# A change to a kernel

A Trainium2 kernel in Tile. Each change is traced through the code before it is run; then its result is given, and at the end why.

## The inputs

From the reference program:

~~~python
D_MODEL = 1024
BATCH = 1
SEQ = 1024
DEPTH = 1
DEC_BATCH = 8
DEC_SEQ = 1
PAST_LEN = 8192
PAGE_SIZE = 128
N_META = 16
D_MIX = D_MODEL
HG_WIDTH = D_MIX // 2
HG_HEAD_DIM = 128
HG_HEADS = HG_WIDTH // HG_HEAD_DIM
HG_CHUNK = 64
SSM_WIDTH = D_MIX - HG_WIDTH
SSM_HEAD_DIM = 64
SSM_HEADS = SSM_WIDTH // SSM_HEAD_DIM
SSM_GROUPS = 2
SSM_STATE = 128
SSM_CHUNK = 128
CONV_WIDTH = 4
CONV_DIM = SSM_WIDTH + 2 * SSM_GROUPS * SSM_STATE
D_FF = 2816
D_IN_PROJ = 4 * HG_WIDTH + SSM_WIDTH + CONV_DIM + SSM_HEADS
SPLITS = (HG_WIDTH, 2 * HG_WIDTH, 3 * HG_WIDTH, 4 * HG_WIDTH,
          4 * HG_WIDTH + SSM_WIDTH, 4 * HG_WIDTH + SSM_WIDTH + CONV_DIM)
EPS = 1e-6
kernel_name = 'hymba_hgrn2_mamba2_macaron_step'
_drawn_inputs = setup_inputs
def setup_inputs(seed: int = 0) -> dict:
    key = jax.random.key(seed)
    ks = jax.random.split(key, 32)
    f32 = jnp.float32
    def nrm(k, shape, scale):
        return scale * jax.random.normal(k, shape, f32)
    L = DEPTH
    dt0 = jnp.exp(jax.random.uniform(ks[20], (L, SSM_HEADS), f32, math.log(1e-3), math.log(1e-1)))
    return {
        'x_prompt': nrm(ks[0], (BATCH, SEQ, D_MODEL), 1.0),
        'x_sample': nrm(ks[1], (DEC_BATCH, DEC_SEQ, D_MODEL), 1.0),
        'state_hgrn': nrm(ks[2], (L, DEC_BATCH, HG_HEADS, HG_HEAD_DIM, HG_HEAD_DIM), 0.3),
        'state_ssm': nrm(ks[3], (L, DEC_BATCH, SSM_HEADS, SSM_HEAD_DIM, SSM_STATE), 0.1),
        'state_conv': nrm(ks[4], (L, DEC_BATCH, CONV_WIDTH - 1, CONV_DIM), 1.0),
        'meta_tokens': nrm(ks[5], (N_META, D_MODEL), 1.0),
        'lb_logits': nrm(ks[6], (L + 1, HG_WIDTH), 0.5),
        'norm_ffn1': 1.0 + nrm(ks[7], (L, D_MODEL), 0.02),
        'w_ffn1_gate': nrm(ks[8], (L, D_MODEL, D_FF), D_MODEL ** -0.5),
        'w_ffn1_up': nrm(ks[9], (L, D_MODEL, D_FF), D_MODEL ** -0.5),
        'w_ffn1_down': nrm(ks[10], (L, D_FF, D_MODEL), D_FF ** -0.5),
        'norm_mix': 1.0 + nrm(ks[11], (L, D_MODEL), 0.02),
        'w_in': nrm(ks[12], (L, D_MODEL, D_IN_PROJ), D_MODEL ** -0.5),
        'hg_norm': 1.0 + nrm(ks[13], (L, HG_WIDTH), 0.02),
        'conv_w': nrm(ks[14], (L, CONV_WIDTH, CONV_DIM), CONV_WIDTH ** -0.5),
        'conv_b': nrm(ks[15], (L, CONV_DIM), 0.01),
        'dt_bias': dt0 + jnp.log(-jnp.expm1(-dt0)),
        'a_log': jnp.log(jax.random.uniform(ks[21], (L, SSM_HEADS), f32, 1.0, 16.0)),
        'd_skip': 1.0 + nrm(ks[16], (L, SSM_HEADS), 0.1),
        'ssm_norm': 1.0 + nrm(ks[17], (L, SSM_WIDTH), 0.02),
        'w_out': nrm(ks[18], (L, D_MIX, D_MODEL), D_MIX ** -0.5),
        'norm_ffn2': 1.0 + nrm(ks[19], (L, D_MODEL), 0.02),
        'w_ffn2_gate': nrm(ks[22], (L, D_MODEL, D_FF), D_MODEL ** -0.5),
        'w_ffn2_up': nrm(ks[23], (L, D_MODEL, D_FF), D_MODEL ** -0.5),
        'w_ffn2_down': nrm(ks[24], (L, D_FF, D_MODEL), D_FF ** -0.5),
        'norm_final': 1.0 + nrm(ks[25], (D_MODEL,), 0.02),
    }
def setup_inputs(seed=0):
    import zlib
    import numpy as np
    out = dict(_drawn_inputs(seed))
    spreads = {}
    factors = {'norm_ffn1': 4.262,
     'hg_norm': 8.0,
     'conv_b': 4.043,
     'ssm_norm': 5.452,
     'norm_ffn2': 8.0,
     'norm_final': 2.804}
    for name, (base, spread) in spreads.items():
        noise = np.random.default_rng([zlib.crc32(name.encode()), seed]).standard_normal(out[name].shape)
        drawn = base * np.exp(spread * noise) if base else spread * noise
        out[name] = __import__('jax').numpy.asarray(drawn.astype(out[name].dtype))
    for name, factor in factors.items():
        out[name] = (out[name] * factor).astype(out[name].dtype)
    return out
~~~

## The kernel

This version passes the check below. Parts that the changes do not touch are left out, as marked.

~~~python
import math
from contextlib import ExitStack
import concourse.bass as bass
import concourse.tile as tile
from concourse import mybir
from concourse.masks import make_identity
from concourse._compat import with_exitstack
F32 = mybir.dt.float32
F32R = mybir.dt.float32r
U8 = mybir.dt.uint8
AF = mybir.ActivationFunctionType
ALU = mybir.AluOpType
PSUM = bass.MemoryType.PSUM
DRAM = bass.MemoryType.DRAM
P = 128
D = 1024
KT = D // P
NM = 16
SEQ = 1024
TP = NM + SEQ
NS = 8
T = TP + NS
DFF = 2816
EPS = 1e-6
CHUNKS = [(0, 350), (350, 350), (700, 348)]
CW = 350
SW = 1056
NH = 4
SLOTS = {"x": 16, "u": 12, "s": 8}
NC = 9
CT = [(128 * c, 128) for c in range(8)] + [(1024, 16)]
LEVELS = [1, 2, 4, 8, 16, 32, 64]
C_Q, C_F, C_I, C_G, C_Z, C_X, C_DT = 0, 512, 1024, 1536, 2048, 2560, 3584
class Pack:
    def __init__(self, K, tag="s"):
        self.K = K
        self.tag = tag
        self.left = 0
    def tile(self, shape, dt=F32):
        n = 1
        for s in shape[1:]:
            n *= s
        if n > self.left:
            self.cur = self.K.slot(self.tag)
            self.left = SW
        t = self.cur[: shape[0], SW - self.left : SW - self.left + n]
        self.left -= n
        if len(shape) == 3:
            t = t.rearrange("p (a b) -> p a b", a=shape[1])
        elif len(shape) == 4:
            t = t.rearrange("p (a b c) -> p a b c", a=shape[1], b=shape[2])
        return t
class Core:
    def __init__(self, ctx, tc):
# ... lines 55 to 57 left out
        self.const = ent(tc.tile_pool(name="const", bufs=1))
        self.wraw = ent(tc.tile_pool(name="wraw", bufs=3))
        self.wsp = ent(tc.tile_pool(name="wsp", bufs=3))
        self.tmp = ent(tc.tile_pool(name="tmp", bufs=2))
        self.sml = ent(tc.tile_pool(name="sml", bufs=2))
        self.acc = ent(tc.tile_pool(name="acc", bufs=4, space=PSUM))
        self.mis = ent(tc.tile_pool(name="mis", bufs=4, space=PSUM))
        self.dram = ent(tc.tile_pool(name="dr", bufs=1, space=DRAM))
        self.big = ent(tc.tile_pool(name="big", bufs=1))
        self.n = 0
    def uid(self, s):
        self.n += 1
        return f"{s}_{self.n}"
    def slot(self, tag, w=SW, dt=F32):
        t = self.big.tile([P, SW], dt, tag=tag, name=self.uid(tag), bufs=SLOTS[tag])
        return t[:, :w]
    def t(self, w=CW, tag="t", bufs=7):
        t = self.tmp.tile([P, CW], F32, tag=tag, name=self.uid(tag), bufs=bufs)
        return t[:, :w]
    def psum(self):
        return self.acc.tile([P, 512], F32, tag="acc", name=self.uid("acc"))
    def psm(self):
        return self.mis.tile([P, 512], F32, tag="mis", name=self.uid("mis"))
    def pack(self, tag="s"):
        return Pack(self, tag)
    def weights(self, ap):
        nk, nc_ = ap.shape[1], ap.shape[2]
        raw = self.wraw.tile([P, 1024], F32, tag="raw", name=self.uid("raw"))
        src = raw.rearrange("p (k c) -> p k c", k=nk)
        self.nc.sync.dma_start(src, ap)
        hi = self.wsp.tile([P, 1024], F32R, tag="whi", name=self.uid("whi"))
        lo = self.wsp.tile([P, 1024], F32R, tag="wlo", name=self.uid("wlo"))
        hv = hi[:, : nk * nc_].rearrange("p (k c) -> p k c", k=nk)
        lv = lo[:, : nk * nc_].rearrange("p (k c) -> p k c", k=nk)
        self.nc.scalar.copy(hv, src)
        self.nc.vector.tensor_sub(lv, src, hv.bitcast(F32))
        return hv, lv
    def mm3(self, ps, whi, wlo, xhi, xlo, first, last):
        mm = self.nc.tensor.matmul
        mm(ps, whi, xhi, start=first, stop=False)
        mm(ps, whi, xlo, start=False, stop=False)
        mm(ps, wlo, xhi, start=False, stop=last)
    def rstd(self, out, ps, w):
        nc = self.nc
        r = self.t(w)
        q = self.t(w)
        nc.scalar.activation(q, ps, AF.Ln, bias=self.eps)
        nc.scalar.activation(r, q, AF.Exp, scale=-0.5, bias=self.lna)
        nc.vector.scalar_tensor_tensor(q, r, -1.0, r, ALU.mult, ALU.mult)
        nc.vector.scalar_tensor_tensor(q, ps, EPS, q, ALU.add, ALU.mult)
        nc.vector.scalar_tensor_tensor(out, q, 3.0 * 2.0 ** (-2.0 / 3.0), r, ALU.add, ALU.mult)
def norm_square(K, h, k, c, sq):
    c0, w = CHUNKS[c]
    nc = K.nc
    hs = h[k][:, c0 : c0 + w]
    if k == 0:
        nc.scalar.activation(sq[:, :w], hs, AF.Square)
    else:
        t = K.t(w)
        nc.scalar.activation(t, hs, AF.Square)
        nc.gpsimd.tensor_add(sq[:, :w], sq[:, :w], t)
def norm_finish(K, h, c, sq, wcol):
    c0, w = CHUNKS[c]
    cs = slice(c0, c0 + w)
    nc = K.nc
    ps = K.psm()
    nc.tensor.matmul(ps[:, :w], K.ones[D], sq[:, :w], start=True, stop=True)
    r = K.t(w)
    K.rstd(r, ps[:, :w], w)
    for k in range(KT):
        xn = K.t(w)
        nc.vector.scalar_tensor_tensor(xn, h[k][:, cs], wcol[:, k : k + 1], r, ALU.mult, ALU.mult)
        nc.scalar.copy(K.xhi[k][:, cs], xn)
        nc.vector.tensor_sub(K.xlo[k][:, cs], xn, K.xhi[k][:, cs].bitcast(F32))
def new_x(K):
    K.xhi, K.xlo = [], []
    for k in range(KT):
        K.xhi.append(K.slot("x", dt=F32R))
        K.xlo.append(K.slot("x", dt=F32R))
def new_sq(K):
    return [K.t(tag="sq", bufs=3) for c in range(3)]
def proj(K, wh, wl, evac, chunks=(0, 1, 2)):
    for c in chunks:
        c0, w = CHUNKS[c]
        ps = K.psum()[: wh.shape[2], :w]
        for k in range(KT):
            K.mm3(ps, wh[:, k], wl[:, k], K.xhi[k][:, c0 : c0 + w], K.xlo[k][:, c0 : c0 + w], k == 0, k == KT - 1)
        evac(c0, w, ps)
def proj_first(K, units):
    for c in (0, 1):
        for wh, wl, evac in units:
            proj(K, wh, wl, evac, (c,))
    for wh, wl, evac in units:
        proj(K, wh, wl, evac, (2,))
def ffn(K, h, wg, wu, wd, after):
    nc = K.nc
    NG = DFF // 256
    wgv = wg.rearrange("(k p) c -> p k c", p=P)
    wuv = wu.rearrange("(k p) c -> p k c", p=P)
    wdv = wd.rearrange("(g j p) c -> g p j c", p=P, j=2)
    def gateup(g):
        hh, hl = [], []
        for j in range(2):
            hh.append(K.slot("u", dt=F32R))
            hl.append(K.slot("u", dt=F32R))
        for j in range(2):
            fs = slice((2 * g + j) * P, (2 * g + j + 1) * P)
            ss = {}
            def ev_g(c0, w, ps):
                ss[c0] = K.t(w)
                nc.scalar.activation(ss[c0], ps, AF.Silu)
            def ev_u(c0, w, ps):
                hd = ss[c0]
                nc.vector.tensor_mul(hd, ps, hd)
                hiv = hh[j][:, c0 : c0 + w]
                nc.scalar.copy(hiv, hd)
                nc.vector.tensor_sub(hl[j][:, c0 : c0 + w], hd, hiv.bitcast(F32))
            units = [(*K.weights(wgv[:, :, fs]), ev_g), (*K.weights(wuv[:, :, fs]), ev_u)]
            if g == 0 and j == 0:
                proj_first(K, units)
            else:
                for un in units:
                    proj(K, *un)
        return hh, hl
    def down(g, hh, hl, last):
        sp = [K.weights(wdv[g, :, :, q * 512 : (q + 1) * 512]) for q in range(2)]
        def one(o, c):
            c0, w = CHUNKS[c]
            dh, dl = sp[o // 4]
            f = (o % 4) * P
            ps = K.psum()
            for j in range(2):
                K.mm3(ps[:, :w], dh[:, j, f : f + P], dl[:, j, f : f + P], hh[j][:, c0 : c0 + w], hl[j][:, c0 : c0 + w], j == 0, j == 1)
            hs = h[o][:, c0 : c0 + w]
            nc.vector.scalar_tensor_tensor(hs, ps[:, :w], 0.5, hs, ALU.mult, ALU.add)
        if not last:
            for o in range(KT):
                for c in range(3):
                    one(o, c)
        else:
            for c in range(3):
                for o in range(KT):
                    one(o, c)
                    after(o, c)
    prev = None
    for g in range(NG):
        cur = gateup(g)
        if prev is not None:
            down(g - 1, *prev, False)
        prev = cur
    down(NG - 1, *prev, True)
def constants(K, a):
    nc = K.nc
    cst = K.const
    K.ident = cst.tile([P, P], F32, name="ident")
    make_identity(nc, K.ident)
    K.ones = {}
    for n in (1, P, 256, D):
        K.ones[n] = cst.tile([P, P], F32, name=f"ones{n}")
        nc.vector.memset(K.ones[n], 1.0 / n)
    K.eps = cst.tile([P, 1], F32, name="eps")
    nc.vector.memset(K.eps, EPS)
    K.lna = cst.tile([P, 1], F32, name="lna")
    nc.vector.memset(K.lna, -math.log(2.0) / 3.0)
    rows = {"norm_ffn1": 8, "norm_mix": 8, "norm_ffn2": 8, "conv_w": 32, "conv_b": 8, "hg_norm": 4, "ssm_norm": 4, "lb_logits": 8}
    off = {}
    n = 0
    prm = K.t(P)
    for name, r in rows.items():
        off[name] = (n, r)
        nc.sync.dma_start(prm[n : n + r, :], a[name].rearrange("l (k p) -> (l k) p" if len(a[name].shape) == 2 else "l j (k p) -> (l j k) p", p=P))
        n += r
    ps = K.psm()
    nc.tensor.transpose(ps[:, :n], prm[:n, :], K.ident[:n, :n])
    K.col = cst.tile([P, n], F32, name="col")
    nc.vector.tensor_copy(K.col, ps[:, :n])
    K.pc = {name: K.col[:, o : o + r] for name, (o, r) in off.items()}
def constants_mix(K, a):
    nc = K.nc
    cst = K.const
    K.tri = cst.tile([P, P], F32, name="tri")
    nc.gpsimd.affine_select(K.tri, K.ones[1], pattern=[[1, P]], compare_op=ALU.is_ge, fill=0.0, base=0, channel_multiplier=-1)
    K.mid = cst.tile([P, P], U8, name="mid")
    nc.gpsimd.tensor_copy(K.mid, K.ident)
    K.mask = {}
    for m in LEVELS:
        nb = 64 // m
        f = K.sml.tile([P, 64], F32, tag="mf", name=K.uid("mf"))
        fv = f.rearrange("p (b i) -> p b i", i=m)
        on = K.ones[1][:, :64].rearrange("p (b i) -> p b i", i=m)
        nc.gpsimd.affine_select(fv, on, pattern=[[-2 * m, nb], [0, m]], compare_op=ALU.is_ge, fill=0.0, base=0, channel_multiplier=1)
        nc.gpsimd.affine_select(fv, fv, pattern=[[2 * m, nb], [0, m]], compare_op=ALU.is_ge, fill=0.0, base=m - 1, channel_multiplier=-1)
        u = cst.tile([P, 64], U8, name=f"mask{m}")
        nc.gpsimd.tensor_copy(u, f)
        K.mask[m] = u
    l0, l1 = K.pc["lb_logits"][:, 0:4], K.pc["lb_logits"][:, 4:8]
    e = K.sml.tile([P, 12], F32, tag="lbe", name="lbe", bufs=1)
# ... lines 255 to 258 left out
    nc.vector.tensor_add(e[:, 8:12], e[:, 0:4], e[:, 4:8])
    nc.vector.reciprocal(e[:, 8:12], e[:, 8:12])
    K.lb = cst.tile([P, 4], F32, name="lb")
    K.oml = cst.tile([P, 4], F32, name="oml")
    nc.vector.tensor_mul(K.lb, e[:, 0:4], e[:, 8:12])
    nc.vector.tensor_scalar(K.oml, K.lb, -1.0, 1.0, ALU.mult, ALU.add)
    K.dtb = cst.tile([P, 8], F32, name="dtb")
    nc.gpsimd.dma_start(K.dtb, a["dt_bias"].to_broadcast([P, 8]))
    K.an = cst.tile([P, 8], F32, name="an")
    nc.gpsimd.dma_start(K.an, a["a_log"].to_broadcast([P, 8]))
    nc.scalar.activation(K.an, K.an, AF.Exp)
    nc.vector.tensor_scalar_mul(K.an, K.an, -1.0)
    K.dcol = cst.tile([P, 4], F32, name="dcol")
    for hf in range(2):
        nc.gpsimd.dma_start(K.dcol[64 * hf : 64 * hf + 64, :], a["d_skip"].rearrange("l (j f) -> f l j", f=2)[hf].to_broadcast([64, 4]))
    K.sel16 = cst.tile([16, 8], F32, name="sel16")
    s2 = K.sml.tile([16, 8], F32, tag="s2", name="s2", bufs=1)
    nc.gpsimd.affine_select(K.sel16, K.ones[1][:16, :8], pattern=[[-1, 8]], compare_op=ALU.is_equal, fill=0.0, base=0, channel_multiplier=1)
    nc.gpsimd.affine_select(s2, K.ones[1][:16, :8], pattern=[[-1, 8]], compare_op=ALU.is_equal, fill=0.0, base=-8, channel_multiplier=1)
    nc.gpsimd.tensor_add(K.sel16, K.sel16, s2)
def load_input(K, a, h, sqs):
    nc = K.nc
    toks = [(0, 16, a["meta_tokens"])]
    for i in range(8):
        toks.append((16 + 128 * i, 128, a["x_prompt"][0, 128 * i : 128 * (i + 1), :]))
    toks.append((TP, NS, a["x_sample"].rearrange("b s d -> (b s) d")))
    done = 0
    for i, (t0, n, src) in enumerate(toks):
        xt = K.slot("u", w=D)
        (nc.scalar if i % 2 else nc.sync).dma_start(xt[:n], src)
        for q in range(2):
            ps = K.psm()
            for k in range(4):
                nc.tensor.transpose(ps[:, k * P : k * P + n], xt[:n, (4 * q + k) * P : (4 * q + k + 1) * P], K.ident[:n, :n])
            for k in range(4):
                if k % 2:
                    nc.scalar.copy(h[4 * q + k][:, t0 : t0 + n], ps[:, k * P : k * P + n])
                else:
                    nc.vector.tensor_copy(h[4 * q + k][:, t0 : t0 + n], ps[:, k * P : k * P + n])
        while done < 3 and sum(CHUNKS[done]) <= t0 + n:
            for k in range(KT):
                norm_square(K, h, k, done, sqs[done])
            norm_finish(K, h, done, sqs[done], K.pc["norm_ffn1"])
            done += 1
def ssm_project(K, a, o):
    nc = K.nc
    wv = a["w_in"][0].rearrange("(k p) c -> p k c", p=P)
    pc = K.pc
    rw = K.sml.tile([P, KT, 8], F32, tag="rdt", name="rdt", bufs=1)
    nc.gpsimd.dma_start(rw, wv[:, :, C_DT : C_DT + 8])
    wd = K.sml.tile([P, KT, 16], F32R, tag="wdt", name="wdt", bufs=1)
    nc.scalar.copy(wd[:, :, 0:8], rw)
    nc.vector.tensor_sub(wd[:, :, 8:16], rw, wd[:, :, 0:8].bitcast(F32))
    dtT = K.slot("u", w=T)[:16]
    def proj_dt(c):
        c0, w = CHUNKS[c]
        ps = K.psum()
        for k in range(KT):
            nc.tensor.matmul(ps[:16, :w], wd[:, k], K.xhi[k][:, c0 : c0 + w], start=k == 0, stop=False)
            nc.tensor.matmul(ps[:16, :w], wd[:, k], K.xlo[k][:, c0 : c0 + w], start=False, stop=k == KT - 1)
        nc.scalar.copy(dtT[:, c0 : c0 + w], ps[:16, :w])
    sc = K.slot("u", w=D)[:24]
    nc.sync.dma_start(sc, a["state_conv"].rearrange("l b j c -> (l b j) c"))
    ps = K.psm()
    for k in range(8):
        nc.tensor.transpose(ps[:, 24 * k : 24 * k + 24], sc[:, k * P : (k + 1) * P], K.ident[:24, :24])
    K.st = K.pack()
    sb = K.st.tile([P, 8, 8, 3])
    nc.vector.tensor_copy(sb.rearrange("p k b j -> p (k b j)"), ps[:, :192])
    nc.sync.dma_start(o["conv_sample"][0, :, 0:2, :], a["state_conv"][0, :, 1:3, :])
    K.xs = []
    def unit(k):
        rt = K.slot("u", w=T + 3)
        nc.gpsimd.memset(rt[:, 0:3], 0.0)
        left = [3]
        def ev(c0, w, ps):
            nc.scalar.copy(rt[:, 3 + c0 : 3 + c0 + w], ps)
            left[0] -= 1
            if left[0] == 0:
                conv(k, rt)
        return (*K.weights(wv[:, :, C_X + k * P : C_X + (k + 1) * P]), ev)
    def conv(k, rt):
# ... lines 341 to 351 left out
        pr = K.psm()
        nc.tensor.transpose(pr[:11, :P], rt[:, TP : TP + 11], K.ident)
        cr = K.sml.tile([16, P], F32, tag="cr", name=K.uid("cr"))
# ... lines 355 to 359 left out
        for un in first:
            proj(K, *un, (c,))
        proj_dt(c)
    for un in first:
# ... lines 364 to 368 left out
def ssm_decay(K, dtT):
    nc = K.nc
    ps = K.psm()
    for c, (t0, n) in enumerate(CT):
        nc.tensor.matmul(ps[:n, 8 * c : 8 * c + 8], dtT[:, t0 : t0 + n], K.sel16, start=True, stop=True)
    nc.tensor.matmul(ps[:8, 72:80], dtT[:, TP:T], K.sel16, start=True, stop=True)
    st = K.st
    def small(name):
        return st.tile([P, 80])
    K.dt = small("dt")
# ... lines 379 to 401 left out
    K.da = da
# ... lines 403 to 407 left out
    K.cum = small("cum")
# ... lines 409 to 411 left out
    last = small("last")
    nc.vector.tensor_copy(last[:, 0:72], pc_[:, 128:200])
    K.wdec = small("wdec")
# ... lines 415 to 418 left out
    K.ecl = small("ecl")
# ... lines 420 to 422 left out
    ct = st.tile([72, P])
    nc.vector.tensor_copy(ct, pt[:72, :P])
    K.cumd = K.dram.tile([72, P], F32, name="cumd")
    nc.sync.dma_start(K.cumd, ct)
def ssm_scan(K, a, o):
    nc = K.nc
    st = K.st
    hts = K.pack()
    hbuf = [hts.tile([P, 512]) for _ in range(2)]
    xs, B, C = K.xs[0:4], K.xs[4:6], K.xs[6:8]
    hT = None
    for c, (t0, n) in enumerate(CT):
# ... lines 435 to 438 left out
        ec, bt, cbm = tk.tile([P, 4, P]), tk.tile([P, 256]), tk.tile([P, 2, P])
        cs = slice(t0, t0 + n)
# ... lines 441 to 459 left out
        for hh in range(8):
# ... lines 461 to 464 left out
        py = K.psm()
        for hh in range(8):
# ... lines 467 to 479 left out
        ps = K.psm()
# ... lines 481 to 496 left out
    expd = ex.tile([8, 4, P])
    o8 = ex.tile([8, 512])
    nc.gpsimd.memset(o8, 1.0)
    nc.gpsimd.affine_select(expd.rearrange("h j (f p) -> h j f p", f=2), o8.rearrange("h (j f p) -> h j f p", j=4, f=2), pattern=[[-2, 4], [-1, 2], [0, 64]], compare_op=ALU.is_equal, fill=0.0, base=0, channel_multiplier=1)
    st = K.pack()
# ... lines 502 to 504 left out
    dT = st.tile([8, 16])
# ... lines 506 to 510 left out
    dec = st.tile([P, 4, 8])
    dx = st.tile([P, 4, 8])
    ys = st.tile([P, 4, 8])
# ... lines 514 to 516 left out
    pr = K.psm()
    for i in range(4):
        nc.tensor.transpose(pr[:8, i * P : (i + 1) * P], (B + C)[i][:, TP:T], K.ident)
    br = st.tile([8, 512])
    nc.scalar.copy(br, pr[:8])
    bd = K.dram.tile([8, 512], F32, name="sbd")
# ... lines 523 to 528 left out
        rows = s[:, 512:1024].rearrange("p (i n) -> p i n", i=4)
        nc.sync.dma_start(sb, sv[0, b])
        nc.sync.dma_start(s[:, 512:1024], bd[b : b + 1, :].to_broadcast([P, 512]))
        jk = K.t(P)
# ... lines 533 to 537 left out
    for j in range(4):
        nc.vector.scalar_tensor_tensor(xs[j][:, TP:T], xs[j][:, TP:T], K.dcol[:, j : j + 1], ys[:, j], ALU.mult, ALU.add)
    K.y = xs
def ssm_gate(K, a):
    nc = K.nc
    wv = a["w_in"][0].rearrange("(k p) c -> p k c", p=P)
    for g in range(2):
        ca = C_Z + 2 * g * P
        for i in range(2):
            y = K.y[2 * g + i]
            def ev(c0, w, ps):
                t = K.t(w)
                nc.scalar.activation(t, ps, AF.Silu)
                nc.vector.tensor_mul(y[:, c0 : c0 + w], y[:, c0 : c0 + w], t)
            proj(K, *K.weights(wv[:, :, ca + i * P : ca + (i + 1) * P]), ev)
        ya, yb = K.y[2 * g], K.y[2 * g + 1]
        for c0, w in CHUNKS:
            cs = slice(c0, c0 + w)
            s0, s1 = K.t(w), K.t(w)
            nc.scalar.activation(s0, ya[:, cs], AF.Square)
            nc.scalar.activation(s1, yb[:, cs], AF.Square)
            nc.vector.tensor_add(s0, s0, s1)
            ps = K.psm()[:, :w]
            nc.tensor.matmul(ps, K.ones[256], s0, start=True, stop=True)
            r = K.t(w)
            K.rstd(r, ps, w)
            for i in range(2):
                y = K.y[2 * g + i]
                nc.vector.scalar_tensor_tensor(y[:, cs], y[:, cs], K.pc["ssm_norm"][:, 2 * g + i : 2 * g + i + 1], r, ALU.mult, ALU.mult)
def hgrn_project(K, a, hd, which):
    nc = K.nc
    wv = a["w_in"][0].rearrange("(k p) c -> p k c", p=P)
    cols = {"q": C_Q, "f": C_F, "v": C_I, "g": C_G}
    lb, oml = K.lb[:, hd : hd + 1], K.oml[:, hd : hd + 1]
    out = {}
    def ev_q(c0, w, ps):
        nc.scalar.activation(out["q"][:, c0 : c0 + w], ps, AF.Silu)
    def ev_f(c0, w, ps):
        f, k = out["f"][:, c0 : c0 + w], out["k"][:, c0 : c0 + w]
        nc.scalar.activation(f, ps, AF.Sigmoid)
        nc.scalar.activation(k, ps, AF.Sigmoid, scale=-1.0)
        nc.vector.tensor_scalar(f, f, oml, lb, ALU.mult, ALU.add)
        nc.vector.tensor_scalar(k, k, oml, None, ALU.mult)
    def ev_v(c0, w, ps):
        nc.scalar.copy(out["v"][:, c0 : c0 + w], ps)
    def ev_g(c0, w, ps):
        nc.scalar.activation(out["g"][:, c0 : c0 + w], ps, AF.Silu)
# ... lines 585 to 591 left out
def hgrn_scan(K, a, o, hd, u):
    nc = K.nc
    q, f, kg, v = u["q"], u["f"], u["k"], u["v"]
    def small(tag, r, w=P):
        return K.sml.tile([r, w], F32, tag=tag, name=K.uid(tag), bufs=1)
# ... lines 597 to 600 left out
        ps = K.psm()
# ... lines 602 to 605 left out
    ps = K.psm()
# ... lines 607 to 610 left out
    vd = K.dram.tile([8, P], F32, name=K.uid("vd"))
    nc.sync.dma_start(vd, vs8)
    qs = small("qs", P, 24)
    for i, src in enumerate((q, f, kg)):
# ... lines 615 to 622 left out
    pv = pp.rearrange("p (c t) -> p c t", c=8)
    s8 = K.psm()
    for half in range(2):
        ps = K.psm()
# ... lines 627 to 633 left out
    for li, m in enumerate(LEVELS):
        nb = 64 // m
        w = TP if m < 16 else 1024
        ps = K.psm()
# ... lines 638 to 652 left out
        fn = fp.tile([P, n])
# ... lines 654 to 660 left out
        ps = K.psm()
# ... lines 662 to 665 left out
    ps = K.psm()
# ... lines 667 to 672 left out
        cc = range(4 * part, min(4 * part + 4, NC))
# ... lines 674 to 699 left out
    for b0 in (0, 4):
        dec = K.slot("s")
        sb = dec[:, 0:512].rearrange("p (b v) -> p b v", b=4)
        vb = dec[:, 512:1024].rearrange("p (b v) -> p b v", b=4)
        nc.sync.dma_start(sb, a["state_hgrn"][0, b0 : b0 + 4, hd].rearrange("b k v -> k b v"))
        nc.sync.dma_start(vb, vd[b0 : b0 + 4].partition_broadcast(P))
        for i in range(4):
            b = b0 + i
            nc.scalar.activation(sb[:, i], sb[:, i], AF.Copy, scale=qs[:, 8 + b : 9 + b])
            nc.vector.scalar_tensor_tensor(sb[:, i], vb[:, i], qs[:, 16 + b : 17 + b], sb[:, i], ALU.mult, ALU.add)
            nc.tensor.matmul(po8[:, 16 + b : 17 + b], sb[:, i], qs[:, b : b + 1], start=True, stop=True)
        nc.sync.dma_start(o["hgrn_sample"][0, b0 : b0 + 4, hd].rearrange("b k v -> k b v"), sb)
    pieces.append((po8, 1024, 24))
    return pieces
def hgrn_out(K, hd, pieces, g):
    nc = K.nc
    for ps, c0, w in pieces:
        cs = slice(c0, c0 + w)
        sq = K.pack()
        s2, r = sq.tile([P, 512]), sq.tile([P, 512])
        nc.scalar.activation(s2[:, :w], ps[:, :w], AF.Square)
        pr = K.psm()
        nc.tensor.matmul(pr[:, :w], K.ones[P], s2[:, :w], start=True, stop=True)
        for b0 in range(0, w, 256):
            bs = slice(b0, min(b0 + 256, w))
            K.rstd(r[:, bs], pr[:, bs], bs.stop - b0)
        nc.vector.scalar_tensor_tensor(r[:, :w], ps[:, :w], K.pc["hg_norm"][:, hd : hd + 1], r[:, :w], ALU.mult, ALU.mult)
        nc.vector.tensor_mul(g[:, cs], r[:, :w], g[:, cs])
def out_operand(K, src, tag):
    nc = K.nc
    hi, lo = K.slot(tag, T, F32R), K.slot(tag, T, F32R)
    nc.scalar.copy(hi, src)
    nc.vector.tensor_sub(lo, src, hi.bitcast(F32))
    return hi, lo
def out_proj(K, a, h, half, ops, after):
    nc = K.nc
    wv = a["w_out"][0].rearrange("(s k p) c -> s p k c", p=P, s=2)[half]
    for cc in range(2):
        for q in range(2):
            f0 = cc * 512 + q * 256
            wh, wl = K.weights(wv[:, :, f0 : f0 + 256])
            for oo in range(2):
                ot = 4 * cc + 2 * q + oo
                for c, (c0, w) in enumerate(CHUNKS):
                    cs = slice(c0, c0 + w)
                    ps = K.psum()
                    for k in range(4):
                        hi, lo = ops[k]
                        K.mm3(ps[:, :w], wh[:, k, oo * P : (oo + 1) * P], wl[:, k, oo * P : (oo + 1) * P], hi[:, cs], lo[:, cs], k == 0, k == 3)
                    nc.vector.tensor_add(h[ot][:, cs], h[ot][:, cs], ps[:, :w])
                    if after is not None:
                        after(ot, c)
def final(K, a, o, h, nf, i):
    nc = K.nc
    t0, n = (16 + 128 * i, 128) if i < 8 else (TP, NS)
    pss = []
    ssq = K.sml.tile([P, 4], F32, tag="ssq", name=K.uid("ssq"))
    for q in range(2):
        ps = K.psm()
        for k in range(4):
            nc.tensor.transpose(ps[:n, k * P : (k + 1) * P], h[4 * q + k][:, t0 : t0 + n], K.ident)
        jk = K.slot("u", w=512)
        nc.scalar.activation(jk[:n], ps[:n], AF.Square, accum_out=ssq[:n, q : q + 1])
        pss.append(ps)
    nc.vector.tensor_add(ssq[:n, 0:1], ssq[:n, 0:1], ssq[:n, 1:2])
    nc.vector.tensor_scalar(ssq[:n, 0:1], ssq[:n, 0:1], 1.0 / D, EPS, ALU.mult, ALU.add)
    nc.scalar.activation(ssq[:n, 1:2], ssq[:n, 0:1], AF.Sqrt)
    nc.vector.reciprocal(ssq[:n, 1:2], ssq[:n, 1:2])
    nc.vector.tensor_mul(ssq[:n, 2:3], ssq[:n, 1:2], ssq[:n, 1:2])
    nc.vector.tensor_mul(ssq[:n, 2:3], ssq[:n, 2:3], ssq[:n, 0:1])
    nc.vector.tensor_scalar(ssq[:n, 2:3], ssq[:n, 2:3], -0.5, 1.5, ALU.mult, ALU.add)
    nc.vector.tensor_mul(ssq[:n, 1:2], ssq[:n, 1:2], ssq[:n, 2:3])
    yt = K.slot("u", w=D)
    for q in range(2):
        qs = slice(512 * q, 512 * q + 512)
        nc.vector.scalar_tensor_tensor(yt[:n, qs], pss[q][:n], ssq[:n, 1:2], nf[:n, qs], ALU.mult, ALU.mult)
    dst = o["y_prompt"][0, 128 * i : 128 * i + 128, :] if i < 8 else o["y_sample"].rearrange("b s d -> (b s) d")
    nc.sync.dma_start(dst, yt[:n])
@with_exitstack
def body(ctx, tc, a, o):
    nc = tc.nc
    K = Core(ctx, tc)
    dbg = o.get("dbg")
    def dump(tiles, w=T):
        for k, t in enumerate(tiles):
            nc.gpsimd.dma_start(dbg[k * P : (k + 1) * P, :w], t[:, :w])
    constants(K, a)
    h = [K.slot("s", w=T) for k in range(KT)]
    new_x(K)
    load_input(K, a, h, new_sq(K))
    hd_ = K.dram.tile([D, T], F32, name="hspill")
    sqs = new_sq(K)
    hx = []
    def after1(k, c):
        norm_square(K, h, k, c, sqs[c])
        if c == 2:
            nc.sync.dma_start(hd_[k * P : (k + 1) * P, :], h[k])
        if k == KT - 1:
            if c == 0:
                new_x(K)
            norm_finish(K, h, c, sqs[c], K.pc["norm_mix"])
    ffn(K, h, a["w_ffn1_gate"][0], a["w_ffn1_up"][0], a["w_ffn1_down"][0], after1)
    if "h1" in o:
        nc.gpsimd.dma_start(o["h1"], hd_)
    constants_mix(K, a)
    md = K.dram.tile([D, T], F32, name="mspill")
    def spill(i, t):
        nc.sync.dma_start(md[i * P : (i + 1) * P, :], t)
    def operand(i, tag):
        t = K.slot("s" if tag == "x" else "u", w=T)
        nc.sync.dma_start(t, md[i * P : (i + 1) * P, :])
        return out_operand(K, t, tag)
    ssm_project(K, a, o)
    ssm_scan(K, a, o)
    for hd in range(NH):
# ... lines 815 to 822 left out
        spill(hd, u["g"])
    if "mix" in o:
        nc.sync.dma_start(o["mix"], md)
    opb = [operand(4 + i, "x") for i in range(4)]
    h = []
    for k in range(KT):
        t = K.slot("s", w=T)
        nc.sync.dma_start(t, hd_[k * P : (k + 1) * P, :])
        h.append(t)
    out_proj(K, a, h, 1, opb, None)
    opa = [operand(i, "u") for i in range(4)]
    sqs2 = new_sq(K)
    def after2(k, c):
        norm_square(K, h, k, c, sqs2[c])
        if k == KT - 1:
            if c == 0:
                new_x(K)
            norm_finish(K, h, c, sqs2[c], K.pc["norm_ffn2"])
    out_proj(K, a, h, 0, opa, after2)
    nf = K.slot("u", w=D)
    nc.sync.dma_start(nf, a["norm_final"][None, :].to_broadcast([P, D]))
    done = [0]
    ends = [16 + 128 * (i + 1) for i in range(8)] + [T]
    def after3(k, c):
        if k == KT - 1:
            while done[0] < 9 and ends[done[0]] <= sum(CHUNKS[c]):
                final(K, a, o, h, nf, done[0])
                done[0] += 1
    ffn(K, h, a["w_ffn2_gate"][0], a["w_ffn2_up"][0], a["w_ffn2_down"][0], after3)
_INS = [
    "x_prompt", "x_sample", "state_hgrn", "state_ssm", "state_conv", "meta_tokens", "lb_logits", "norm_ffn1",
    "w_ffn1_gate", "w_ffn1_up", "w_ffn1_down", "norm_mix", "w_in", "hg_norm", "conv_w", "conv_b", "dt_bias",
    "a_log", "d_skip", "ssm_norm", "w_out", "norm_ffn2", "w_ffn2_gate", "w_ffn2_up", "w_ffn2_down", "norm_final",
]
_OUTS = [
    ("y_prompt", (1, SEQ, D)),
    ("y_sample", (NS, 1, D)),
    ("hgrn_prompt", (1, 1, NH, P, P)),
    ("ssm_prompt", (1, 1, 8, 64, P)),
    ("conv_prompt", (1, 1, 3, D)),
    ("hgrn_sample", (1, NS, NH, P, P)),
    ("ssm_sample", (1, NS, 8, 64, P)),
    ("conv_sample", (1, NS, 3, D)),
]
def kernel(**inputs):
# ... lines 868 to 873 left out
    for name in _INS:
        x = _np.ascontiguousarray(inputs[name])
        arrays[f"in_{name}_dram"] = x
        a[name] = nc.dram_tensor(f"in_{name}_dram", x.shape, mybir.dt.from_np(x.dtype), kind="ExternalInput").ap()
    for i, (name, shape) in enumerate(_OUTS):
        o[name] = nc.dram_tensor(f"out_{i}_dram", shape, F32, kind="ExternalOutput").ap()
# ... lines 880 to 884 left out
~~~

## The check

Each version is built for the chip and then run in the instruction-level simulator with its race detector on. The run must end, and the outputs must be finite and agree with the reference within bounds. A version can fail by a data race, a semaphore race, a deadlock, NaN or inf, wrong values, a read of memory that it has not written, or a refusal by the build. The simulator fills memory that was never written with NaN and refuses most reads of bytes that still belong to an earlier tile. Tile gives a tile its slot at its first write; tiles of one tag take their slots in the order in which the code first writes them, while other ready work may be reordered; a deadlock over slots is found when the kernel is built. The race detector takes semaphore waits and drains, with what follows from them, as order. Queue order serves between TensorE's matmuls and transposes, except in the row-tile case below; on another engine it does not order a compute instruction's write after an earlier compute instruction's read, whatever the distance. It also counts as data races, when nothing orders them, two engines on one PSUM bank and 32-partition quadrant, reads included; two matmuls from different row tiles of one tiling mode into one bank and quadrant; and two Pool instructions in which different Q7 cores both read or both write the same 16 partitions, the cores being counted from each operand's start partition. A wait on an engine's compute instruction covers its earlier compute instructions. Most reads of SBUF or PSUM bytes last written under another tensor's name are refused, padding included.

## Change 1, to the kernel above

~~~diff
--- before.py
+++ after.py
@@ -22,11 +22,11 @@
 T = TP + NS
 DFF = 2816
 EPS = 1e-6
-CHUNKS = [(0, 350), (350, 350), (700, 348)]
-CW = 350
+CHUNKS = [(0, 384), (384, 384), (768, 280)]
+CW = 384
 SW = 1056
 NH = 4
-SLOTS = {"x": 16, "u": 12, "s": 8}
+SLOTS = {"u": 12, "s": 8}
 NC = 9
 CT = [(128 * c, 128) for c in range(8)] + [(1024, 16)]
 LEVELS = [1, 2, 4, 8, 16, 32, 64]
@@ -80,13 +80,16 @@
         return self.mis.tile([P, 512], F32, tag="mis", name=self.uid("mis"))
     def pack(self, tag="s"):
         return Pack(self, tag)
-    def weights(self, ap):
+    def weights(self, ap, tag=None):
         nk, nc_ = ap.shape[1], ap.shape[2]
         raw = self.wraw.tile([P, 1024], F32, tag="raw", name=self.uid("raw"))
         src = raw.rearrange("p (k c) -> p k c", k=nk)
         self.nc.sync.dma_start(src, ap)
-        hi = self.wsp.tile([P, 1024], F32R, tag="whi", name=self.uid("whi"))
-        lo = self.wsp.tile([P, 1024], F32R, tag="wlo", name=self.uid("wlo"))
+        if tag is None:
+            hi = self.wsp.tile([P, 1024], F32R, tag="whi", name=self.uid("whi"))
+            lo = self.wsp.tile([P, 1024], F32R, tag="wlo", name=self.uid("wlo"))
+        else:
+            hi, lo = self.slot(tag, dt=F32R), self.slot(tag, dt=F32R)
         hv = hi[:, : nk * nc_].rearrange("p (k c) -> p k c", k=nk)
         lv = lo[:, : nk * nc_].rearrange("p (k c) -> p k c", k=nk)
         self.nc.scalar.copy(hv, src)
@@ -97,8 +100,13 @@
         mm(ps, whi, xhi, start=first, stop=False)
         mm(ps, whi, xlo, start=False, stop=False)
         mm(ps, wlo, xhi, start=False, stop=last)
-    def rstd(self, out, ps, w):
+    def rstd(self, out, ps, w, after=None):
         nc = self.nc
+        if after is not None:
+            with self.tc.issue_after(after.ins):
+                ld = nc.scalar.preload_act_table_set("natural_log_exp_and_others")
+            with self.tc.issue_after(ld.ins):
+                return self.rstd(out, ps, w)
         r = self.t(w)
         q = self.t(w)
         nc.scalar.activation(q, ps, AF.Ln, bias=self.eps)
@@ -111,29 +119,28 @@
     nc = K.nc
     hs = h[k][:, c0 : c0 + w]
     if k == 0:
-        nc.scalar.activation(sq[:, :w], hs, AF.Square)
-    else:
-        t = K.t(w)
-        nc.scalar.activation(t, hs, AF.Square)
-        nc.gpsimd.tensor_add(sq[:, :w], sq[:, :w], t)
-def norm_finish(K, h, c, sq, wcol):
+        return nc.scalar.activation(sq[:, :w], hs, AF.Square)
+    t = K.t(w)
+    r = nc.scalar.activation(t, hs, AF.Square)
+    nc.gpsimd.tensor_add(sq[:, :w], sq[:, :w], t)
+    return r
+def norm_finish(K, h, c, sq, wcol, after):
     c0, w = CHUNKS[c]
     cs = slice(c0, c0 + w)
     nc = K.nc
     ps = K.psm()
     nc.tensor.matmul(ps[:, :w], K.ones[D], sq[:, :w], start=True, stop=True)
     r = K.t(w)
-    K.rstd(r, ps[:, :w], w)
+    K.rstd(r, ps[:, :w], w, after)
     for k in range(KT):
         xn = K.t(w)
         nc.vector.scalar_tensor_tensor(xn, h[k][:, cs], wcol[:, k : k + 1], r, ALU.mult, ALU.mult)
         nc.scalar.copy(K.xhi[k][:, cs], xn)
         nc.vector.tensor_sub(K.xlo[k][:, cs], xn, K.xhi[k][:, cs].bitcast(F32))
 def new_x(K):
-    K.xhi, K.xlo = [], []
-    for k in range(KT):
-        K.xhi.append(K.slot("x", dt=F32R))
-        K.xlo.append(K.slot("x", dt=F32R))
+    K.xh, K.xl = (K.big.tile([P, KT, T], F32R, tag=n, name=K.uid(n), bufs=1) for n in ("xh", "xl"))
+    K.xhi = [K.xh[:, k] for k in range(KT)]
+    K.xlo = [K.xl[:, k] for k in range(KT)]
 def new_sq(K):
     return [K.t(tag="sq", bufs=3) for c in range(3)]
 def proj(K, wh, wl, evac, chunks=(0, 1, 2)):
@@ -179,18 +186,21 @@
                 for un in units:
                     proj(K, *un)
         return hh, hl
-    def down(g, hh, hl, last):
-        sp = [K.weights(wdv[g, :, :, q * 512 : (q + 1) * 512]) for q in range(2)]
+    def down(gs, hids, chunk_major):
+        sp = [[K.weights(wdv[g, :, :, q * 512 : (q + 1) * 512], "u" if len(gs) == 2 and q == 1 else None) for q in range(2)] for g in gs]
         def one(o, c):
             c0, w = CHUNKS[c]
-            dh, dl = sp[o // 4]
             f = (o % 4) * P
             ps = K.psum()
-            for j in range(2):
-                K.mm3(ps[:, :w], dh[:, j, f : f + P], dl[:, j, f : f + P], hh[j][:, c0 : c0 + w], hl[j][:, c0 : c0 + w], j == 0, j == 1)
+            n = len(gs) * 2
+            for i in range(n):
+                dh, dl = sp[i // 2][o // 4]
+                hh, hl = hids[i // 2]
+                j = i % 2
+                K.mm3(ps[:, :w], dh[:, j, f : f + P], dl[:, j, f : f + P], hh[j][:, c0 : c0 + w], hl[j][:, c0 : c0 + w], i == 0, i == n - 1)
             hs = h[o][:, c0 : c0 + w]
             nc.vector.scalar_tensor_tensor(hs, ps[:, :w], 0.5, hs, ALU.mult, ALU.add)
-        if not last:
+        if not chunk_major:
             for o in range(KT):
                 for c in range(3):
                     one(o, c)
@@ -202,10 +212,11 @@
     prev = None
     for g in range(NG):
         cur = gateup(g)
-        if prev is not None:
-            down(g - 1, *prev, False)
+        if g == NG - 1:
+            down([g - 1, g], [prev, cur], True)
+        elif prev is not None:
+            down([g - 1], [prev], False)
         prev = cur
-    down(NG - 1, *prev, True)
 def constants(K, a):
     nc = K.nc
     cst = K.const
@@ -276,30 +287,58 @@
     nc.gpsimd.affine_select(K.sel16, K.ones[1][:16, :8], pattern=[[-1, 8]], compare_op=ALU.is_equal, fill=0.0, base=0, channel_multiplier=1)
     nc.gpsimd.affine_select(s2, K.ones[1][:16, :8], pattern=[[-1, 8]], compare_op=ALU.is_equal, fill=0.0, base=-8, channel_multiplier=1)
     nc.gpsimd.tensor_add(K.sel16, K.sel16, s2)
-def load_input(K, a, h, sqs):
-    nc = K.nc
-    toks = [(0, 16, a["meta_tokens"])]
-    for i in range(8):
-        toks.append((16 + 128 * i, 128, a["x_prompt"][0, 128 * i : 128 * (i + 1), :]))
-    toks.append((TP, NS, a["x_sample"].rearrange("b s d -> (b s) d")))
-    done = 0
-    for i, (t0, n, src) in enumerate(toks):
+def token_rows(i, meta, prompt, sample):
+    if i == 0:
+        return [(0, NM, meta), (NM, P - NM, prompt[0 : P - NM, :])] if meta is not None else [(NM, P - NM, prompt[0 : P - NM, :])]
+    t0 = P * i - NM
+    if i < 8:
+        return [(0, P, prompt[t0 : t0 + P, :])]
+    return [(0, NM, prompt[t0:SEQ, :]), (NM, NS, sample)]
+def load_input(K, a, h):
+    nc = K.nc
+    meta, prompt, sample = a["meta_tokens"], a["x_prompt"][0], a["x_sample"].rearrange("b s d -> (b s) d")
+    wrow = K.wsp.tile([P, D], F32, tag="wlo", name="wrow")
+    nc.gpsimd.dma_start(wrow, a["norm_ffn1"].to_broadcast([P, D]))
+    tiles = []
+    for i in range(9):
         xt = K.slot("u", w=D)
-        (nc.scalar if i % 2 else nc.sync).dma_start(xt[:n], src)
-        for q in range(2):
+        n = 0
+        for r0, nr, src in token_rows(i, meta, prompt, sample):
+            (nc.scalar if i % 2 else nc.sync).dma_start(xt[r0 : r0 + nr], src)
+            n = r0 + nr
+        tiles.append((xt, n))
+    for i, (xt, n) in enumerate(tiles):
+        ts = slice(P * i, P * i + n)
+        xn = K.slot("u", w=D)
+        st = K.sml.tile([P, 4], F32, tag="st0", name=K.uid("st0"), bufs=3)
+        v, r, q = st[:n, 0:1], st[:n, 1:2], st[:n, 2:3]
+        nc.scalar.activation(xn[:n], xt[:n], AF.Square, accum_out=v)
+        token_rstd(K, v, r, q)
+        nc.vector.scalar_tensor_tensor(xn[:n], xt[:n], r, wrow[:n], ALU.mult, ALU.mult)
+        for b in range(2):
             ps = K.psm()
             for k in range(4):
-                nc.tensor.transpose(ps[:, k * P : k * P + n], xt[:n, (4 * q + k) * P : (4 * q + k + 1) * P], K.ident[:n, :n])
+                nc.tensor.transpose(ps[:, k * P : k * P + n], xn[:n, (4 * b + k) * P : (4 * b + k + 1) * P], K.ident[:n, :n])
+            pv = ps.rearrange("p (k t) -> p k t", k=4)[:, :, :n]
+            hi, lo = K.xh[:, 4 * b : 4 * b + 4, ts], K.xl[:, 4 * b : 4 * b + 4, ts]
+            nc.scalar.copy(hi, pv)
+            nc.vector.tensor_sub(lo, pv, hi.bitcast(F32))
+    for i, (xt, n) in enumerate(tiles):
+        for b in range(2):
+            ps = K.psum()
             for k in range(4):
-                if k % 2:
-                    nc.scalar.copy(h[4 * q + k][:, t0 : t0 + n], ps[:, k * P : k * P + n])
-                else:
-                    nc.vector.tensor_copy(h[4 * q + k][:, t0 : t0 + n], ps[:, k * P : k * P + n])
-        while done < 3 and sum(CHUNKS[done]) <= t0 + n:
-            for k in range(KT):
-                norm_square(K, h, k, done, sqs[done])
-            norm_finish(K, h, done, sqs[done], K.pc["norm_ffn1"])
-            done += 1
+                nc.tensor.transpose(ps[:, k * P : k * P + n], xt[:n, (4 * b + k) * P : (4 * b + k + 1) * P], K.ident[:n, :n])
+            for k in range(4):
+                (nc.scalar.copy if k % 2 else nc.vector.tensor_copy)(h[4 * b + k][:, P * i : P * i + n], ps[:, k * P : k * P + n])
+def token_rstd(K, v, r, q):
+    nc = K.nc
+    nc.vector.tensor_scalar(v, v, 1.0 / D, EPS, ALU.mult, ALU.add)
+    nc.scalar.activation(r, v, AF.Sqrt)
+    nc.vector.reciprocal(r, r)
+    nc.vector.tensor_mul(q, r, r)
+    nc.vector.tensor_mul(q, q, v)
+    nc.vector.tensor_scalar(q, q, -0.5, 1.5, ALU.mult, ALU.add)
+    nc.vector.tensor_mul(r, r, q)
 def ssm_project(K, a, o):
     nc = K.nc
     wv = a["w_in"][0].rearrange("(k p) c -> p k c", p=P)
@@ -555,12 +594,12 @@
             cs = slice(c0, c0 + w)
             s0, s1 = K.t(w), K.t(w)
             nc.scalar.activation(s0, ya[:, cs], AF.Square)
-            nc.scalar.activation(s1, yb[:, cs], AF.Square)
+            an = nc.scalar.activation(s1, yb[:, cs], AF.Square)
             nc.vector.tensor_add(s0, s0, s1)
             ps = K.psm()[:, :w]
             nc.tensor.matmul(ps, K.ones[256], s0, start=True, stop=True)
             r = K.t(w)
-            K.rstd(r, ps, w)
+            K.rstd(r, ps, w, an)
             for i in range(2):
                 y = K.y[2 * g + i]
                 nc.vector.scalar_tensor_tensor(y[:, cs], y[:, cs], K.pc["ssm_norm"][:, 2 * g + i : 2 * g + i + 1], r, ALU.mult, ALU.mult)
@@ -717,64 +756,57 @@
         cs = slice(c0, c0 + w)
         sq = K.pack()
         s2, r = sq.tile([P, 512]), sq.tile([P, 512])
-        nc.scalar.activation(s2[:, :w], ps[:, :w], AF.Square)
+        an = nc.scalar.activation(s2[:, :w], ps[:, :w], AF.Square)
         pr = K.psm()
         nc.tensor.matmul(pr[:, :w], K.ones[P], s2[:, :w], start=True, stop=True)
         for b0 in range(0, w, 256):
             bs = slice(b0, min(b0 + 256, w))
-            K.rstd(r[:, bs], pr[:, bs], bs.stop - b0)
+            K.rstd(r[:, bs], pr[:, bs], bs.stop - b0, an if b0 == 0 else None)
         nc.vector.scalar_tensor_tensor(r[:, :w], ps[:, :w], K.pc["hg_norm"][:, hd : hd + 1], r[:, :w], ALU.mult, ALU.mult)
         nc.vector.tensor_mul(g[:, cs], r[:, :w], g[:, cs])
-def out_operand(K, src, tag):
-    nc = K.nc
-    hi, lo = K.slot(tag, T, F32R), K.slot(tag, T, F32R)
-    nc.scalar.copy(hi, src)
-    nc.vector.tensor_sub(lo, src, hi.bitcast(F32))
-    return hi, lo
 def out_proj(K, a, h, half, ops, after):
     nc = K.nc
     wv = a["w_out"][0].rearrange("(s k p) c -> s p k c", p=P, s=2)[half]
-    for cc in range(2):
-        for q in range(2):
-            f0 = cc * 512 + q * 256
-            wh, wl = K.weights(wv[:, :, f0 : f0 + 256])
-            for oo in range(2):
-                ot = 4 * cc + 2 * q + oo
-                for c, (c0, w) in enumerate(CHUNKS):
-                    cs = slice(c0, c0 + w)
-                    ps = K.psum()
-                    for k in range(4):
-                        hi, lo = ops[k]
-                        K.mm3(ps[:, :w], wh[:, k, oo * P : (oo + 1) * P], wl[:, k, oo * P : (oo + 1) * P], hi[:, cs], lo[:, cs], k == 0, k == 3)
-                    nc.vector.tensor_add(h[ot][:, cs], h[ot][:, cs], ps[:, :w])
-                    if after is not None:
-                        after(ot, c)
-def final(K, a, o, h, nf, i):
-    nc = K.nc
-    t0, n = (16 + 128 * i, 128) if i < 8 else (TP, NS)
+    def one(un, ot, c):
+        wh, wl = un
+        oo = ot % 2
+        c0, w = CHUNKS[c]
+        cs = slice(c0, c0 + w)
+        ps = K.psum()
+        for k in range(4):
+            hi, lo = ops[k]
+            K.mm3(ps[:, :w], wh[:, k, oo * P : (oo + 1) * P], wl[:, k, oo * P : (oo + 1) * P], hi[:, cs], lo[:, cs], k == 0, k == 3)
+        nc.vector.tensor_add(h[ot][:, cs], h[ot][:, cs], ps[:, :w])
+    if after is None:
+        for q in range(4):
+            un = K.weights(wv[:, :, q * 256 : (q + 1) * 256])
+            for ot in (2 * q, 2 * q + 1):
+                for c in range(3):
+                    one(un, ot, c)
+    else:
+        units = [K.weights(wv[:, :, q * 256 : (q + 1) * 256], "u" if q >= 2 else None) for q in range(4)]
+        for c in range(3):
+            for ot in range(KT):
+                one(units[ot // 2], ot, c)
+                after(ot, c)
+def final(K, a, o, h, nf, yt, i):
+    nc = K.nc
+    t0, n = P * i, min(P, T - P * i)
     pss = []
-    ssq = K.sml.tile([P, 4], F32, tag="ssq", name=K.uid("ssq"))
-    for q in range(2):
+    st = K.sml.tile([P, 4], F32, tag="ssq", name=K.uid("ssq"))
+    for b in range(2):
         ps = K.psm()
         for k in range(4):
-            nc.tensor.transpose(ps[:n, k * P : (k + 1) * P], h[4 * q + k][:, t0 : t0 + n], K.ident)
-        jk = K.slot("u", w=512)
-        nc.scalar.activation(jk[:n], ps[:n], AF.Square, accum_out=ssq[:n, q : q + 1])
+            nc.tensor.transpose(ps[:n, k * P : (k + 1) * P], h[4 * b + k][:, t0 : t0 + n], K.ident)
+        nc.scalar.activation(yt[:n, 512 * b : 512 * b + 512], ps[:n], AF.Square, accum_out=st[:n, b : b + 1])
         pss.append(ps)
-    nc.vector.tensor_add(ssq[:n, 0:1], ssq[:n, 0:1], ssq[:n, 1:2])
-    nc.vector.tensor_scalar(ssq[:n, 0:1], ssq[:n, 0:1], 1.0 / D, EPS, ALU.mult, ALU.add)
-    nc.scalar.activation(ssq[:n, 1:2], ssq[:n, 0:1], AF.Sqrt)
-    nc.vector.reciprocal(ssq[:n, 1:2], ssq[:n, 1:2])
-    nc.vector.tensor_mul(ssq[:n, 2:3], ssq[:n, 1:2], ssq[:n, 1:2])
-    nc.vector.tensor_mul(ssq[:n, 2:3], ssq[:n, 2:3], ssq[:n, 0:1])
-    nc.vector.tensor_scalar(ssq[:n, 2:3], ssq[:n, 2:3], -0.5, 1.5, ALU.mult, ALU.add)
-    nc.vector.tensor_mul(ssq[:n, 1:2], ssq[:n, 1:2], ssq[:n, 2:3])
-    yt = K.slot("u", w=D)
-    for q in range(2):
-        qs = slice(512 * q, 512 * q + 512)
-        nc.vector.scalar_tensor_tensor(yt[:n, qs], pss[q][:n], ssq[:n, 1:2], nf[:n, qs], ALU.mult, ALU.mult)
-    dst = o["y_prompt"][0, 128 * i : 128 * i + 128, :] if i < 8 else o["y_sample"].rearrange("b s d -> (b s) d")
-    nc.sync.dma_start(dst, yt[:n])
+    nc.vector.tensor_add(st[:n, 0:1], st[:n, 0:1], st[:n, 1:2])
+    token_rstd(K, st[:n, 0:1], st[:n, 2:3], st[:n, 3:4])
+    for b in range(2):
+        qs = slice(512 * b, 512 * b + 512)
+        nc.vector.scalar_tensor_tensor(yt[:n, qs], pss[b][:n], st[:n, 2:3], nf[:n, qs], ALU.mult, ALU.mult)
+    for r0, nr, dst in token_rows(i, None, o["y_prompt"][0], o["y_sample"].rearrange("b s d -> (b s) d")):
+        nc.sync.dma_start(dst, yt[r0 : r0 + nr])
 @with_exitstack
 def body(ctx, tc, a, o):
     nc = tc.nc
@@ -786,18 +818,18 @@
     constants(K, a)
     h = [K.slot("s", w=T) for k in range(KT)]
     new_x(K)
-    load_input(K, a, h, new_sq(K))
+    load_input(K, a, h)
     hd_ = K.dram.tile([D, T], F32, name="hspill")
     sqs = new_sq(K)
     hx = []
     def after1(k, c):
-        norm_square(K, h, k, c, sqs[c])
+        an = norm_square(K, h, k, c, sqs[c])
         if c == 2:
             nc.sync.dma_start(hd_[k * P : (k + 1) * P, :], h[k])
         if k == KT - 1:
             if c == 0:
                 new_x(K)
-            norm_finish(K, h, c, sqs[c], K.pc["norm_mix"])
+            norm_finish(K, h, c, sqs[c], K.pc["norm_mix"], an)
     ffn(K, h, a["w_ffn1_gate"][0], a["w_ffn1_up"][0], a["w_ffn1_down"][0], after1)
     if "h1" in o:
         nc.gpsimd.dma_start(o["h1"], hd_)
@@ -805,10 +837,12 @@
     md = K.dram.tile([D, T], F32, name="mspill")
     def spill(i, t):
         nc.sync.dma_start(md[i * P : (i + 1) * P, :], t)
-    def operand(i, tag):
-        t = K.slot("s" if tag == "x" else "u", w=T)
+    def operand(i, hi, lo, tag):
+        t = K.slot(tag, w=T)
         nc.sync.dma_start(t, md[i * P : (i + 1) * P, :])
-        return out_operand(K, t, tag)
+        nc.scalar.copy(hi, t)
+        nc.vector.tensor_sub(lo, t, hi.bitcast(F32))
+        return hi, lo
     ssm_project(K, a, o)
     ssm_scan(K, a, o)
     for hd in range(NH):
@@ -823,31 +857,33 @@
         spill(hd, u["g"])
     if "mix" in o:
         nc.sync.dma_start(o["mix"], md)
-    opb = [operand(4 + i, "x") for i in range(4)]
+    new_x(K)
+    opb = [operand(4 + i, K.xhi[i], K.xlo[i], "s") for i in range(4)]
     h = []
     for k in range(KT):
         t = K.slot("s", w=T)
         nc.sync.dma_start(t, hd_[k * P : (k + 1) * P, :])
         h.append(t)
     out_proj(K, a, h, 1, opb, None)
-    opa = [operand(i, "u") for i in range(4)]
+    opa = [operand(i, K.slot("u", T, F32R), K.slot("u", T, F32R), "u") for i in range(4)]
     sqs2 = new_sq(K)
     def after2(k, c):
-        norm_square(K, h, k, c, sqs2[c])
+        an = norm_square(K, h, k, c, sqs2[c])
         if k == KT - 1:
             if c == 0:
                 new_x(K)
-            norm_finish(K, h, c, sqs2[c], K.pc["norm_ffn2"])
+            norm_finish(K, h, c, sqs2[c], K.pc["norm_ffn2"], an)
     out_proj(K, a, h, 0, opa, after2)
-    nf = K.slot("u", w=D)
-    nc.sync.dma_start(nf, a["norm_final"][None, :].to_broadcast([P, D]))
-    done = [0]
-    ends = [16 + 128 * (i + 1) for i in range(8)] + [T]
+    rows = []
     def after3(k, c):
+        if not rows:
+            for n in ("xh", "xl"):
+                t = K.big.tile([P, KT, T], F32, tag=n, name=K.uid(n), bufs=1)
+                rows.extend(t[:, k, :D] for k in range(KT))
+            nc.sync.dma_start(rows[0], a["norm_final"][None, :].to_broadcast([P, D]))
         if k == KT - 1:
-            while done[0] < 9 and ends[done[0]] <= sum(CHUNKS[c]):
-                final(K, a, o, h, nf, done[0])
-                done[0] += 1
+            for i in range(3 * c, 3 * c + 3):
+                final(K, a, o, h, rows[0], rows[1 + i], i)
     ffn(K, h, a["w_ffn2_gate"][0], a["w_ffn2_up"][0], a["w_ffn2_down"][0], after3)
 _INS = [
     "x_prompt", "x_sample", "state_hgrn", "state_ssm", "state_conv", "meta_tokens", "lb_logits", "norm_ffn1",
~~~

### Trace

1. The diff, hunk by hunk.
   - `CHUNKS` becomes 384/384/280, `CW` 384, and `SLOTS` loses "x".
   - `weights` can place hi/lo in a `big` tag.
   - `rstd` gains a table preload with ordering edges, and `norm_square` returns an instruction.
   - `new_x` makes two tiles `[P, 8, 1048]`, tags "xh"/"xl", `bufs=1`.
   - `down` joins the last two groups in one PSUM group, with some weights in "u".
   - `load_input` normalises token-major rows; `token_rows` and `token_rstd` are new.
   - `ssm_gate` and `hgrn_out` pass `an`.
   - `out_proj` goes chunk-major with four weight units.
   - `final` takes a row `yt` in old x space.
   - `body` rewires `operand`, `new_x` and `after3`.

2. Chunks. 384+384+280 = 1048 = T. Each fits one 512-column PSUM bank. Tag "t" is `[P, CW]`, so w=384 fits. `hgrn_out` steps by 256. Unseen uses of `CW` in conv are left out.

3. Space, in bytes per partition.
   - xh+xl: 2·8·1048·4 = 67072 (before: 16·4224 = 67584). "u" 50688, "s" 33792. wraw 12288, wsp 24576.
   - tmp: 10·1536 = 15360 (before 14080).
   - const: 512+2048+64+320+512+128+448+192 = 4224.
   - Sum: 208000.
   - sml printed: mf 512, lbe 64, s2 32, rdt 256, wdt 512, cr 1024, ssq 64, st0 96, qs 96 = 2656.
   - Total 210656 of about 208 KiB, the trn2 figure the Trainium skill gives under "SBUF — State Buffer" (224 KiB less 16 KiB scratch). About 2,200 remain for the hidden `small` tags in `hgrn_scan`, at most 512 each with the default width. The growth is 1280−512+96 = 864. Four such tags fit and five would not. The hidden lines are partly left out, so this stays a residual risk.

4. Does `load_input` starve "u"? Nine `xt` are first written by DMA, then `xn` 0, 1, 2 take slots 10 to 12. `xn` 3 needs any one slot of the tag released, and `xn` 0's will do; the last readers of `xn` 0 are the transposes of tile 0, which need only "mis" banks that the hi copy and lo subtract free. The last `xn` is number 8. The second loop then reads `xt` through "acc" and frees them. `hh`/`hl` of `gateup(0)` come later in both the "u" and the "acc" order. No cycle exists.

5. Rows. i=0: meta 0..15, prompt[0:112] in 16..127. i=4: prompt[496:624], columns 512..639. i=8: prompt[1008:1024] in 0..15, sample in 16..23, n=24, columns 1024..1047. Are rows 24..127 read? Every use slices `[:n]`, and `ps` is viewed `[:, :, :n]`, exactly what the transposes wrote (`k * P : k * P + n`). Only written bytes are read.

6. First norm values. `accum_out=v` gives the sum of squares; `v/D+EPS`, Sqrt, reciprocal, then `r*(1.5-0.5*v*r*r)`, one Newton step. `xn` is then `xt*r*wrow`, replacing the squares. The weight row is broadcast like `dt_bias`, shape (1, 1024). `wrow` is in tag "wlo" with the same bytes and is released after tile 8. The weights' `lo` tiles queue behind it, with nothing in the load waiting for them.

7. PSUM readers in the load. ScalarE writes `hi` from `pv` and VectorE reads `pv` with `hi`, so the second follows the first. In the second loop, k odd and even use two engines on one bank. Under "PSUM — Partial Sum Buffer" the Trainium skill says even two readers collide in one bank and quadrant. Tile serialises two engines' accesses to a bank within one tensor, and each `ps` is one tensor. No data race follows.

8. `down([9, 10])`. At g=10 the "u" slots hold groups 8, 9 and 10: 4+4+4 = 12 at most. `down([8])` was traced at g=9, so group 8 frees its 4. The new weights take q=1 hi/lo for two groups: 4, giving 4+4+4 = 12. "whi"/"wlo" hold two q=0 units of 3. "raw" rotates, released by the copy and subtract. Accumulation: i=0..3, start at i==0, stop at i==3, `sp[i // 2][o // 4]` and `hids[i // 2]` pair groups rightly. A middle trip, o=5, c=1: f=128, columns 384..767 and `sp[..][1]`. F32R views are written by `nc.scalar.copy` and `tensor_sub`, as in the other tags.

9. Could a bufs=1 xh deadlock? Ffn1: `after1` calls `new_x` at k=7, c=0, after every `gateup` matmul has been traced, and `down` reads no xh. New xh waits only for those. Body: the second `new_x` follows the last `hgrn_project`; four of eight planes are written and `out_proj` half 1 reads `ops[0..3]` alone. `after2`'s `new_x` follows all half-1 matmuls; half 0 reads `opa` in "u". No new tile waits on a reader of its own successor.

10. "u" in `out_proj` half 0. Operands: 2 each, 8 in all, with one transient `t` each: at i=3, 6+1+2 = 9. Units q=2, 3 take 4: 8+4 = 12 once each `t` is released by its copy and subtract. "whi" holds 2 of 3. `nf` no longer holds a slot. ffn2's `hh` waits for the operands' last matmuls, which precede it. ot=7: `units[3]`, oo=1, columns 896..1023 of the output. Correct.

11. `after3`. On the first call xh is claimed by the DMA of `rows[0]`; gateup reads are over. `rows[1..7]` are xh planes and `rows[8]`, `rows[9]` xl planes; indices reach 1+8 = 9 of 16. Is any row read unwritten? `yt[:n]` is fully written by two 512-wide instructions before the store. Final i=0..2 covers tokens 0..383 after chunk 0, i=3..5 to 767, i=6..8 to 1047. `h` is updated before `after`. For i=0, `token_rows(0, None, ...)` stores rows 16..127 only; i=8 stores 16 prompt rows and 8 samples.

12. Rows in `final`: `st` columns 0, 1 by `accum_out`, summed, then v=0, r=2, q=3. No overlap. Two "mis" banks per call of 4 are freed by the last VectorE reads.

13. Ordering edges. `after` is a Square; the preload follows it and Ln/Exp follow the preload. Ln already needs the ones matmul, which needs that Square, so the edges point forward only. The engine-only edge leaves VectorE untouched. Could another table be active at Ln? The Trainium skill, in "ScalarE: Activation LUTs", says a back-end pass puts a load before each activation that needs one, and the named set holds both ln and exp. `self.tc` is set, if anywhere, in the left-out lines of `__init__`. In `hgrn_out` only b0=0 passes `an`.

14. Removed names. `out_operand` and the "x" tag have no printed user left; `K.slot("x")` in hidden lines cannot be checked. `norm_finish` has two callers, both passing `an`. Removed `jk` slots took no wait that anything else needed.

15. Weighing. No printed line gives a race, an unwritten read or a wrong index. The riskiest new accesses are the exactly full "u" tag in `down([9, 10])`, closed by `down([g - 1], [prev], False)` at g=9 freeing group 8, and the reuse of xh by `rows`, closed by every gateup preceding it. The residual risk is a build refusal over space or the preload call. The forecast is a pass.

Verdict before the run: it passes the check (chance of passing: 82 in 100).

### Result

The version passed the check.

## Why change 1 passed

A near version deadlocked:

~~~text
DeadlockException: Deadlock detected!
Tile u_2227_18401 (needed by I-18403, InstTensorTensor from kernel.py::96) is waiting for a slot of tag 'u' of pool 'big' (bufs=12); all of that tag's slots are held by u_1571_12604, u_2118_17460, u_2119_17461, u_2120_17462, u_2121_17463, u_2182_18022, u_2183_18023, u_2184_18024, u_2185_18025, u_2220_18388, u_2221_18389, u_2226_18400.
Tile acc_2248_18591 (needed by I-18592, InstMatmult from kernel.py::100) is waiting for a slot of tag 'acc' of pool 'acc' (bufs=4); all of that tag's slots are held by acc_2232_18460, acc_2233_18474, acc_2234_18488, acc_2235_18502.
[cut]
~~~

From that version to this one:

~~~diff
--- before.py
+++ after.py
@@ -790,10 +790,9 @@
                 one(units[ot // 2], ot, c)
                 after(ot, c)
-def final(K, a, o, h, nf, i):
+def final(K, a, o, h, nf, yt, i):
     nc = K.nc
     t0, n = P * i, min(P, T - P * i)
     pss = []
     st = K.sml.tile([P, 4], F32, tag="ssq", name=K.uid("ssq"))
-    yt = K.slot("u", w=D)
     for b in range(2):
         ps = K.psm()
@@ -876,11 +875,14 @@
             norm_finish(K, h, c, sqs2[c], K.pc["norm_ffn2"], an)
     out_proj(K, a, h, 0, opa, after2)
-    nf = K.slot("u", w=D)
-    nc.sync.dma_start(nf, a["norm_final"][None, :].to_broadcast([P, D]))
-    tiles = [(0, 3), (3, 6), (6, 9)]
+    rows = []
     def after3(k, c):
+        if not rows:
+            for n in ("xh", "xl"):
+                t = K.big.tile([P, KT, T], F32, tag=n, name=K.uid(n), bufs=1)
+                rows.extend(t[:, k, :D] for k in range(KT))
+            nc.sync.dma_start(rows[0], a["norm_final"][None, :].to_broadcast([P, D]))
         if k == KT - 1:
-            for i in range(*tiles[c]):
-                final(K, a, o, h, nf, i)
+            for i in range(3 * c, 3 * c + 3):
+                final(K, a, o, h, rows[0], rows[1 + i], i)
     ffn(K, h, a["w_ffn2_gate"][0], a["w_ffn2_up"][0], a["w_ffn2_down"][0], after3)
 _INS = [
~~~

One of the tightest places is tag `u` (`bufs=12`) in `down([g - 1, g], [prev, cur], True)`. The hidden tiles of groups 9 and 10 take 4+4. The q = 1 weights of both groups, placed by `"u" if len(gs) == 2 and q == 1`, take 4 more: exactly 12. All stay live until the last chunk's matmuls, so a thirteenth long-lived tile cannot fit.

The near version had one: `nf = K.slot("u", w=D)`, loaded before ffn2 and read only by `final`. Its message fits. `u_1571` is likely `nf`, `u_2118` to `u_2121` group 9, `u_2182` to `u_2185` group 10, and `u_2220`, `u_2221`, `u_2226` three of the four weight tiles. The waiting `u_2227`, written by an `InstTensorTensor`, is the last `lo`. Without it the outputs with `o // 4 == 1` cannot finish. The four held `acc` tiles are likely those, and `nf` is not released before the `final` calls that need them.

Here `nf` is `rows[0]`, a plane of a new `xh` tile made in `after3`. Its DMA waits for the `gateup` matmuls that read the old `xh`, and `down` reads none of it. The deciding rule is that slots are held until the last reader; that a deadlock over slots is found at build comes from the check's text, and which tiles held them from the message.

On a chip. No chip run of this version is shown, and a pass in the simulator leaves that open.

The trace in hindsight. Step 8 decided it: 4+4+4 = 12 of 12 slots in `down([9, 10])`. The other half is in step 10, "`nf` no longer holds a slot", and in step 11, where the `rows[0]` DMA claims xh after the gateup reads. Step 8 itself did not say that one extra long-lived tile would break the count, and step 15 credited the release of group 8 rather than the move of `nf`.

Recounting step 3 gives 208000 + 2656 = 210656 bytes, leaving about 2,200 below the limit of about 208 KiB. The pass settles its doubt about the hidden `small` tags, and also the preload call and `self.tc` of step 13 and the hidden uses of tag "x" in step 14. Those three steps rested partly on left-out lines.

To carry over. When a change fills a tag to exactly its `bufs`, count every tile of that tag live across that point, including one loaded early and read only at the end, and check that moved tiles wait only on readers already traced.
